# A change to a kernel

A Trainium2 kernel in raw Bass. Each change is traced through the code before it is run; then its result is given, and at the end why.

## The inputs

From the reference program:

~~~python
D_MODEL = 1024
BATCH = 1
SEQ = 512
DEPTH = 1
MIX_WIDTH = D_MODEL
ATT_WIDTH = MIX_WIDTH // 2
ATT_HEAD_DIM = 64
ATT_HEADS = ATT_WIDTH // ATT_HEAD_DIM
ROT_DIM = ATT_HEAD_DIM // 4
ROPE_THETA = 500000.0
MOBA_BLOCK = 256
MOBA_TOPK = 3
Q_CHUNK = 128
MLSTM_WIDTH = MIX_WIDTH - ATT_WIDTH
MLSTM_HEADS = 4
MLSTM_HEAD_DIM = MLSTM_WIDTH // MLSTM_HEADS
MLSTM_CHUNK = 64
CONV_WIDTH = 4
NORM_EPS = 1e-6
IN_SPLITS = (ATT_WIDTH,) * 4 + (MLSTM_WIDTH,) * 5 + (MLSTM_HEADS,) * 2
kernel_name = 'hybrid_moba_mlstm_block'
_drawn_inputs = setup_inputs
def setup_inputs(seed: int = 0) -> dict:
    key = jax.random.key(seed)
    ks = jax.random.split(key, 12)
    f32 = jnp.float32
    nrm = lambda k, shape: jax.random.normal(k, shape, f32)
    in_cols = sum(IN_SPLITS)
    return {
        'x': nrm(ks[0], (BATCH, SEQ, D_MODEL)),
        'pre_norm_g': 1.0 + 0.05 * nrm(ks[1], (DEPTH, D_MODEL)),
        'w_in': nrm(ks[2], (DEPTH, D_MODEL, in_cols)) * D_MODEL ** -0.5,
        'mlstm_i_bias': 0.1 * nrm(ks[3], (DEPTH, MLSTM_HEADS)),
        'mlstm_f_bias': jnp.linspace(3.0, 6.0, MLSTM_HEADS, dtype=f32)[None, :] + 0.01 * nrm(ks[4], (DEPTH, MLSTM_HEADS)),
        'conv_w': nrm(ks[5], (DEPTH, CONV_WIDTH, 2 * MLSTM_WIDTH)) * CONV_WIDTH ** -0.5,
        'conv_b': 0.01 * nrm(ks[6], (DEPTH, 2 * MLSTM_WIDTH)),
        'attn_out_g': 1.0 + 0.05 * nrm(ks[7], (DEPTH, ATT_WIDTH)),
        'mlstm_out_g': 1.0 + 0.05 * nrm(ks[8], (DEPTH, MLSTM_WIDTH)),
        'w_out': nrm(ks[9], (DEPTH, MIX_WIDTH, D_MODEL)) * MIX_WIDTH ** -0.5,
        'post_norm_g': 1.0 + 0.05 * nrm(ks[10], (DEPTH, D_MODEL)),
    }
def setup_inputs(seed=0):
    import zlib
    import numpy as np
    out = dict(_drawn_inputs(seed))
    spreads = {}
    factors = {'mlstm_i_bias': 200.0, 'conv_b': 8.0, 'mlstm_out_g': 12.237, 'attn_out_g': 3.435}
    for name, (base, spread) in spreads.items():
        noise = np.random.default_rng([zlib.crc32(name.encode()), seed]).standard_normal(out[name].shape)
        drawn = base * np.exp(spread * noise) if base else spread * noise
        out[name] = jnp.asarray(drawn.astype(out[name].dtype))
    for name, factor in factors.items():
        out[name] = (out[name] * factor).astype(out[name].dtype)
    return out
~~~

## The kernel

This version passes the check below. Parts that the changes do not touch are left out, as marked.

~~~python
from contextlib import ExitStack
import numpy as np
import concourse.bass as bass
from concourse import mybir
F32 = mybir.dt.float32
F32R = mybir.dt.float32r
ALU = mybir.AluOpType
ACT = mybir.ActivationFunctionType
P = 128
SEQ = 512
D = 1024
NT = SEQ // P
NK = D // P
AW = 512
AH, DH = 8, 64
MH, MD = 4, 128
MV = MD + 2
# ... lines 18 to 26 left out
SLOTS = [("in", "cols", k, MVC) for k in range(NK)]
for _h, _c in enumerate((AZ, AK, AV, AQ)):
    for _m in (MQ, MK):
        SLOTS += [("in", "heads", k, _m + _h * MD) for k in (0, 4)]
    SLOTS += [("in", "cols", k, _c) for k in range(NK)]
for _c in (MZ, MO):
    SLOTS += [("in", "cols", k, _c) for k in range(NK)]
for _r in (4, 0):
    SLOTS += [("out", "cols", _r + k, c * AW) for c in range(2) for k in range(4)]
S_MV, S_AZ, S_AK, S_AV, S_AQ, S_MZ, S_MO, S_OM, S_OA = 0, 12, 24, 36, 48, 56, 64, 72, 80
# ... lines 37 to 42 left out
X_CHUNKS = ((0, 1), (1, 1), (2, 2), (4, 2), (6, 2))
X_OF = [c for c, (_k, _n) in enumerate(X_CHUNKS) for _ in range(_n)]
X_BEFORE = {0: 0, 1: 1, 2: 2, 3: 3, 4: 4}
FIRST_ON_POOL = S_MO
def on_pool(n):
    return n >= FIRST_ON_POOL
R_PRE, R_AG, R_MG, R_CB, R_CW, R_END = 0, 8, 12, 16, 24, 56
F_X = 0
F_E, F_PM, F_ACC, F_U, F_END = 0, 1280, 2304, 4096, 5128
F_SM, F_P, F_YA, F_Y = 0, 1024, 2048, 3072
R_MV, R_QK, R_P, R_KT, R_V, R_SIZE = 0, 4160, 6208, 8768, 12864, 16960
R_PT, R_QT = 0, 4608
P_AT = [0, 512, 896, 1152]
NU = NT * AH
UNITS = [("mv", t) for t in range(NT)]
for _h, _g in enumerate(("az", "ak", "av", "aq")):
    UNITS += [("qk", 2 * _h), ("qk", 2 * _h + 1)] + [(_g, t) for t in range(NT)]
UNITS += [(_g, t) for _g in ("mz", "mo") for t in range(NT)] + [("om", n) for n in range(2 * NT)]
UNIT_SLOT = {("mv", 3): 8, ("az", 3): S_AZ + 8, ("ak", 3): S_AK + 8, ("av", 3): S_AV + 8, ("aq", 3): S_AQ + 8,
             ("mz", 3): S_MZ + 8, ("mo", 3): S_MO + 8, ("om", 3): S_OM + 4, ("om", 7): S_OM + 8}
UNIT_SLOT.update({("qk", n): S_Q[n // 2] + 2 * (n % 2) + 2 for n in range(2 * MH)})
# ... lines 64 to 84 stand in the diff
    for _k in range(NK):
        _at = PART_AT[NK * _n + _k]
        _event(_at, "z_part", _n, _k)
        if _n == NT - 1:
            _event(_at + 1, "cut", S_OM + _k)
    _event(_at + 1, "z", _n)
for _n in range(2 * NT):
    for _k in range(4):
        _at = PART_AT[NT * NK + 4 * _n + _k]
        _event(_at, "om", _n, _k)
# ... lines 95 to 102 stand in the diff
OA_ORDER = ((0, 0, 27), (1, 0, 28), (0, 1, 30), (1, 1, 33), (2, 0, 35), (2, 1, 36), (3, 0, 37), (3, 1, 38))
OA_OF = {(_i, _c): _n for _n, (_i, _c, _at) in enumerate(OA_ORDER)}
# ... lines 105 to 123 stand in the diff
def _sharers():
# ... lines 125 to 143 stand in the diff
    return NT - 1 - u // AH, u % AH
def build(nc, x, pre_g, w_in, i_bias, f_bias, conv_w, conv_b, attn_g, mlstm_g, w_out, post_g, rope, out):
    with ExitStack() as ctx:
        def sb(name, shape, dt=F32):
            return ctx.enter_context(nc.sbuf_tensor(name, shape, dt))
        def sem(name):
            return ctx.enter_context(nc.semaphore(name))
        xT_hi = sb("xT_hi", [P, NK, SEQ], F32R)
        xT_lo = sb("xT_lo", [P, NK, SEQ], F32R)
        w_raw = sb("w_raw", [P, RAW, AW])
        w_hi = sb("w_hi", [P, RING, AW], F32R)
        w_lo = sb("w_lo", [P, RING, AW], F32R)
        farena = sb("farena", [P, F_END])
        rarena = sb("rarena", [P, R_SIZE], F32R)
        silu_az = sb("silu_az", [P, NT, AW])
        gy = sb("gy", [P, 2, NT, AW])
        stage = sb("stage", [P, NT, AW])
        rbc = sb("rbc", [P, SEQ])
        gains = sb("gains", [P, AW])
        ident = sb("ident", [P, P])
        ones = sb("ones", [P, P])
# ... lines 165 to 171 left out
        wg_raw = sb("wg_raw", [P, NK, 8])
        wg_hi = sb("wg_hi", [P, NK, 32], F32R)
        wg_lo = sb("wg_lo", [P, NK, 32], F32R)
# ... lines 175 to 193 left out
        mx = sb("mx", [P, NU])
        rsum = sb("rsum", [P, NU])
        rrec = sb("rrec", [P, NU])
# ... lines 197 to 202 left out
        bank = [ctx.enter_context(nc.psum_tensor(f"bank{i}", [P, 512], F32)) for i in range(8)]
        def f_part(at, *shape):
            n = int(np.prod(shape))
            v = farena[:, at:at + n]
            return v if len(shape) == 1 else v.rearrange("p (a b) -> p a b", a=shape[0]) if len(shape) == 2 \
                else v.rearrange("p (a b c) -> p a b c", a=shape[0], b=shape[1])
        def r_part(at, *shape):
            n = int(np.prod(shape))
            v = rarena[:, at:at + n]
# ... lines 212 to 224 left out
        gate, ym = gy[:, 0], gy[:, 1]
# ... lines 226 to 233 left out
        ya = f_part(F_YA, 2, AW)
# ... lines 235 to 307 left out
        z_done = sem("z_done")
        mz_done = sem("mz_done")
        mz_gated = sem("mz_gated")
# ... lines 311 to 318 left out
        turn_lo = sem("turn_lo")
# ... lines 320 to 333 left out
        masked = sem("masked")
# ... lines 335 to 337 left out
        pt_lo = sem("pt_lo")
# ... lines 339 to 345 left out
        om_done = sem("om_done")
        oa_ps = sem("oa_ps")
        y_done = sem("y_done")
# ... lines 349 to 357 left out
        def projected(eng, *p):
            if p in UNIT_SLOT:
                eng.wait_ge(w_used, UNIT_SLOT[p])
            else:
                eng.wait_ge(proj_ps, sum(1 for q in UNITS[:UNITS.index(p) + 1] if q not in UNIT_SLOT))
        def low_done(eng, n):
            eng.wait_ge(w_lo_done[n % 2], n // 2 + 1)
        def shared(kind, n):
            return bank[SHARED[kind, n][0]]
        def turn_tile(n):
            _, kind, i = TURNS[n]
            return (0, i) if kind == "ym" else (4, NT - 1 - i)
# ... lines 370 to 376 left out
        def _(sp):
# ... lines 378 to 382 left out
            for n, (mat, kind, k, c) in enumerate(SLOTS):
# ... lines 384 to 388 left out
                if kind == "cols":
                    src = w[0, k * P:(k + 1) * P, c:c + AW]
                    dst = w_raw[:, n % RAW, :]
                else:
                    src = w[0, k * P:(k + 4) * P, c:c + MD].rearrange("(k p) c -> p k c", p=P)
                    dst = w_raw[:, n % RAW, :].rearrange("p (k c) -> p k c", k=4)
                sp.dma_start(dst, src).then_inc(raw_in[n % RAW], 16)
                if n == NK - 1:
# ... lines 397 to 402 left out
                if n == S_AV + 4:
# ... lines 404 to 410 left out
            sp.wait_ge(turn_ps, TURN_OF["ya", 1] + 1)
# ... lines 412 to 425 left out
        def _(g):
            def rows_of(p):
                return p.rearrange("o (c p) -> (o c) p", p=P)
            g.memset(ident[:], 0.0).then_inc(cleared, 1)
            g.wait_ge(cleared, 1)
            g.affine_select(out=ident[:], in_=ident[:], compare_op=ALU.not_equal, fill=1.0, base=0,
# ... lines 432 to 454 left out
            def rsqrt(dst, src):
                return g.tensor_tensor(dst, src, mhalf[:, 0:src.shape[1]], ALU.pow)
# ... lines 457 to 476 left out
            def cut(n):
# ... lines 478 to 495 left out
            for b in range(S_MZ + 2, LAST_SLOT + 1):
                cut(b + AHEAD)
                if b == S_MZ + 2:
                    head_rsqrt(2 * MH - 2)
                if b == S_MZ + 4:
                    head_rsqrt(2 * MH - 1)
            def ym_gain(t):
                g.wait_ge(ym_done, 2 * MH)
                g.wait_ge(gain_in, 32)
                g.tensor_tensor(ym[:, t, :], ym[:, t, :], gains[:], ALU.mult).then_inc(ym_gained, 1)
            def ym_gate(t):
                g.wait_ge(mz_gated, t + 1)
                g.wait_ge(ym_gained, t + 1)
                g.tensor_tensor(gate[:, t, :], gate[:, t, :], ym[:, t, :], ALU.mult).then_inc(gate_done, 1)
            def ya_norm(i):
                t = NT - 1 - i
                yv = ya[:, i % 2, :].rearrange("p (h d) -> p h d", h=AH)
                g.wait_ge(rrec_done, i + 1)
                g.wait_ge(ya_summed, 2 * i + 2)
                g.tensor_tensor(yv, yv, rrec[:, AH * i:AH * i + AH].unsqueeze(2).to_broadcast([P, AH, DH]),
                                ALU.mult).then_inc(ya_done, 1)
                g.wait_ge(ya_done, i + 1)
                g.wait_ge(az_gained, t + 1)
                g.tensor_tensor(silu_az[:, t, :], ya[:, i % 2, :], silu_az[:, t, :], ALU.mult).then_inc(ya_gated, 1)
            def y_gain(i, c):
                n = OA_OF[i, c]
                g.wait_ge(post_in, 16)
                g.wait_ge(ssy_done, n + 1)
                g.tensor_tensor(yb[:, i % 2, c * AW:(c + 1) * AW], yb[:, i % 2, c * AW:(c + 1) * AW],
                                post[:, c * AW:(c + 1) * AW], ALU.mult).then_inc(y_gained, 1)
            for s in range(STEPS):
                for kind, what in EVENTS.get(s, ()):
# ... lines 528 to 534 stand in the diff
                        rsqrt(ra[:, i:i + 1], msa[:, i:i + 1]).then_inc(ra_done, 1)
                    elif kind == "y_sq" and i < NT - 1:
                        y_gain(*what)
                    elif kind == "y_fin":
                        g.wait_ge(msy_done, i + 1)
                        rsqrt(ry[:, i:i + 1], msy[:, i:i + 1]).then_inc(ry_done, 1)
                if s < 2:
                    ym_gain(2 * s)
                    ym_gain(2 * s + 1)
                if 3 <= s < 3 + NT:
                    ym_gate(s - 3)
        def az_evac(a, t):
            projected(a, "az", t)
            a.wait_ge(ssx_done, NT)
            a.activation(silu_az[:, t, :], bank[t][:], ACT.Silu, scale=rx[:, t:t + 1]).then_inc(az_done, 1)
        def mz_evac(a, t):
            projected(a, "mz", t)
            a.wait_ge(rx_half_done, 1)
            a.activation(gate[:, t, :], bank[t][:], ACT.Tanh, scale=rx_half[:, t:t + 1]).then_inc(mz_done, 1)
        def z_evac(a, t):
            projected(a, "mo", t)
            a.wait_ge(rx_half_done, 1)
# ... lines 557 to 559 left out
            a.activation(tmp[:, t % 2, :], shared("z", t)[:], ACT.Tanh, scale=rx_half[:, t:t + 1]).then_inc(z_done, 1)
        def om_evac(a, n):
            c, t = n // NT, n % NT
            projected(a, "om", n)
            a.wait_ge(turn_ps, TURN_OF["ym", t] + 1)
            a.wait_ge(ym_gated, t + 1)
            a.activation(y_mlstm[:, c, t, :], shared("om", n)[:], ACT.Copy).then_inc(om_done, 1)
# ... lines 567 to 571 left out
        def _(a):
            def cut(n):
# ... lines 574 to 579 left out
            def x_hi(k):
                a.wait_ge(xt_ps, k + 1)
                a.wait_ge(par_done, 1)
                a.activation(xT_hi[:, k, :], bank[4 + k % 2][:], ACT.Copy, scale=pcol[:, R_PRE + k:R_PRE + k + 1])\
# ... lines 584 to 597 left out
            cut(0)
            x_hi(1)
            cut(1)
            for k in range(2, NK):
                cut(k)
# ... lines 603 to 607 left out
            for n in range(RING, RING + 4):
                cut(n)
# ... lines 610 to 629 left out
                w = SEQ - P * j
                a.wait_ge(pm_done, n + 1)
                if h:
                    a.wait_ge(mpv_ps, 2 * h)
                a.activation(pm_hi[:, P_AT[j]:P_AT[j] + w], pm[:, n % 2, 0:w], ACT.Copy).then_inc(pm_hi_done, 1)
            def k_copy(t):
                projected(a, "ak", t)
                a.activation(keys[:, t, :], bank[t][:], ACT.Copy, scale=rx[:, t:t + 1]).then_inc(k_raw, 1)
            def v_high(t):
                projected(a, "av", t)
                a.activation(v_hl[:, t * AH:(t + 1) * AH, 0:DH], bank[t][:].rearrange("p (h d) -> p h d", h=AH),
                             ACT.Copy, scale=rx[:, t:t + 1]).then_inc(v_hi_done, 1)
            def q_copy(i):
                t = NT - 1 - i
                projected(a, "aq", i)
                a.wait_ge(kt_ps, NT)
                a.activation(queries[:, i, :], bank[i][:], ACT.Copy, scale=rx[:, t:t + 1]).then_inc(q_raw, 1)
            def q_high(i):
                a.wait_ge(qt_ps, i + 1)
                a.activation(qT[:, 2 * i, :], bank[4 + i % 2][:], ACT.Copy).then_inc(qt_hi, 1)
            def turn_high(n):
# ... lines 651 to 657 stand in the diff
                    cut(b + AHEAD - 2)
                    cut(b + AHEAD - 1)
                if b == S_MZ + 1:
                    for i in range(NT):
                        q_copy(i)
                cut(b + AHEAD)
                if b == S_QK:
                    a.wait_ge(onep_done, 1)
                    a.activation(rows[0], rows[2], ACT.Ln).then_inc(ln_done, 1)
                if b == S_QK + 7:
                    a.wait_ge(aT_done, 1)
                    a.activation(emt[:], bank[6][:, 0:NT * 32].rearrange("p (t c) -> p t c", t=NT)[:, :, 16:16 + MH],
                                 ACT.Exp).then_inc(emt_done, 1)
                for h in range(MH):
                    if b - 2 in PE_ST and PE_ST[b - 2][0] == h:
                        pm_high(*PE_ST[b - 2])
                    for c in range(2):
                        if b == S_Q[h] + 2 * c + 5:
                            conv_silu(2 * h + c)
                        if b == ST_AT[h] + c:
                            decays(h, 2 * c)
                            decays(h, 2 * c + 1)
                for c in range(2):
                    for t in (2 * c, 2 * c + 1):
                        if b == S_AK - 3 + c:
                            az_evac(a, t)
                        if b == S_AV - 3 + c:
                            k_copy(t)
                        if b == S_AQ - 3 + c:
# ... lines 687 to 694 stand in the diff
                for kind, done in (("ya", ssa_done), ("y", ssy_done)):
                    if squares[kind]:
                        a.wait_ge(done, squares[kind])
            def exp_of(s):
                n = (unit(s)[0] + 1) * P
                a.wait_ge(masked, s + 1)
                if s >= 2:
                    a.wait_ge(pt_ps, s - 1)
                a.activation(prob[:, s % 2, 0:n], sm[:, s % 2, 0:n], ACT.Exp, scale=-1.0, bias=mx[:, s:s + 1],
                             accum_out=rsum[:, s:s + 1]).then_inc(prob_done, 1)
            def pt_high(u):
                n = (unit(u)[0] + 1) * P
                a.wait_ge(pt_ps, u + 1)
                if u >= 2:
                    a.wait_ge(pv_ps, u - 1)
                a.activation(pT[:, 2 * (u % 2), 0:n], bank[4 + u % 2][:, 0:n], ACT.Copy).then_inc(pt_hi, 1)
            for s in range(STEPS):
                events = EVENTS.get(s, ())
                for kind, what in events:
                    if kind == "mz":
                        mz_evac(a, *what)
                    elif kind == "z":
                        z_evac(a, *what)
                    elif kind == "om_out":
                        om_evac(a, *what)
                    elif kind == "cut":
                        cut(*what)
                if LAG_T <= s < NU + LAG_T:
                    pt_high(s - LAG_T)
                if s < NU:
                    exp_of(s)
# ... lines 726 to 734 stand in the diff
                        junk_free()
                        squares["ya"] += 1
                        a.activation(gains[:], ya[:, i % 2, :], ACT.Square,
                                     accum_out=ssa[:, i:i + 1]).then_inc(ssa_done, 1)
                    elif kind == "y_sq":
                        i, c = what
                        a.wait_ge(y_done, OA_OF[i, c] + 1)
                        junk_free()
                        squares["y"] += 1
                        a.activation(gains[:], yb[:, i % 2, c * AW:(c + 1) * AW], ACT.Square,
                                     accum_out=ssy[:, 2 * i + c:2 * i + c + 1]).then_inc(ssy_done, 1)
        @block.vector
        def _(v):
            links = [0]
            def link(ins):
                links[0] += 1
                ins.then_inc(vchain, 1)
                v.wait_ge(vchain, links[0])
            def f32(ap):
                return ap.bitcast(F32)
            def cut(n):
# ... lines 756 to 769 left out
            def x_low(k):
                v.wait_ge(xt_hi, k + 1)
                v.scalar_tensor_tensor(out=xT_lo[:, k, :], in0=bank[4 + k % 2][:],
                                       scalar=pcol[:, R_PRE + k:R_PRE + k + 1], in1=f32(xT_hi[:, k, :]), op0=ALU.mult,
                                       op1=ALU.subtract).then_inc(xt_lo, 1)
            x_low(0)
            cut(0)
            x_low(1)
            cut(1)
            for k in range(2, NK):
                cut(k)
# ... lines 781 to 783 left out
            for q in range(2):
                raw = wg_raw[:, :, 4 * q:4 * q + 4].unsqueeze(2).to_broadcast([P, NK, NT, MH])
# ... lines 786 to 798 left out
            for t in range(NT):
                v.tensor_scalar(rbc[:, t * P:(t + 1) * P], ident[:], rx[:, t:t + 1], None,
                                ALU.mult).then_inc(diag_done, 1)
            cut(RING)
            cut(RING + 1)
# ... lines 804 to 814 left out
            cut(RING + 2)
            cut(RING + 3)
# ... lines 817 to 876 left out
            def pm_low(h, j):
# ... lines 878 to 880 left out
                part = (slice(None), slice(P_AT[j], P_AT[j] + w))
                v.tensor_tensor(pm_lo[part], pm[:, n % 2, 0:w], f32(pm_hi[part]), ALU.subtract).then_inc(pm_lo_done, 1)
# ... lines 883 to 902 left out
            def head_norm(n):
# ... lines 904 to 907 left out
                for q in range(2):
                    ins = v.tensor_scalar(ym[:, t0 + q, h * MD:(h + 1) * MD], pv[:, q, 0:MD], mva[:, q, 0:1],
                                          hsc[:, q:q + 1], ALU.subtract, ALU.mult)
                ins.then_inc(ym_done, 1)
            def rope(buf, t):
                xs = buf.rearrange("p (h d) -> p h d", h=AH)
                ra_, rb = (rtmp[:, q, :].rearrange("p (h d) -> p h d", h=AH) for q in range(2))
                def table(at, n):
                    return rope_sb[:, t, at:at + n].unsqueeze(1).to_broadcast([P, AH, n])
# ... lines 917 to 920 left out
            def kt_low(t):
                part = (slice(None), slice(None), slice(t * P, (t + 1) * P))
                v.wait_ge(kt_hi, t + 1)
                v.tensor_tensor(kT_lo[part], bank[4 + t % 2][:].rearrange("p (k c) -> p k c", k=4), f32(kT_hi[part]),
                                ALU.subtract).then_inc(kt_lo, 1)
            def v_low(t):
                part = v_hl[:, t * AH:(t + 1) * AH]
                v.wait_ge(v_hi_done, t + 1)
                v.scalar_tensor_tensor(out=part[:, :, DH:], in0=bank[t][:].rearrange("p (h d) -> p h d", h=AH),
                                       scalar=rx[:, t:t + 1], in1=f32(part[:, :, 0:DH]), op0=ALU.mult,
# ... lines 931 to 943 left out
            def q_low(i):
                v.wait_ge(qt_hi, i + 1)
                v.tensor_tensor(qT[:, 2 * i + 1, :], bank[4 + i % 2][:], f32(qT[:, 2 * i, :]),
                                ALU.subtract).then_inc(qt_lo, 1)
            for b in range(S_QK, LAST_SLOT + 1):
                if b == S_QK:
                    cut(b + AHEAD - 2)
                    cut(b + AHEAD - 1)
                if b - 2 in PE_ST:
                    weighted(*PE_ST[b - 2])
                cut(b + AHEAD)
# ... lines 955 to 963 left out
                        .then_inc(aT_done, 1)
                if b - 3 in PE_ST:
                    pm_low(*PE_ST[b - 3])
                if b - 3 in PE_PV:
                    head_norm(2 * PE_PV[b - 3][0] + PE_PV[b - 3][1])
                if b - 2 in PE_PV:
                    head_stats(2 * PE_PV[b - 2][0] + PE_PV[b - 2][1])
                for h in range(MH):
                    for c in range(2):
                        if b == S_Q[h] + 2 * c + 6:
                            qk_low(2 * h + c)
                        if b == S_Q[h] + 2 * c + 3:
                            conv_in(2 * h + c)
                            conv(2 * h + c)
                for c in range(2):
                    if b == S_AQ - 3 + c:
                        v_low(2 * c)
                        v_low(2 * c + 1)
                if S_AV - 2 <= b < S_AV - 2 + NT:
                    k_rope(b - S_AV + 2)
                if KT_AT + 2 <= b < KT_AT + 2 + NT:
# ... lines 985 to 997 stand in the diff
                v.scalar_tensor_tensor(out=gate[:, t, :], in0=gate[:, t, :], scalar=1.0, in1=bank[t][:], op0=ALU.add,
                                       op1=ALU.mult).then_inc(mz_gated, 1)
            def z_gate(t):
                v.wait_ge(z_done, t + 1)
                v.wait_ge(gate_done, t + 1)
                v.scalar_tensor_tensor(out=ym[:, t, :], in0=tmp[:, t % 2, :], scalar=1.0, in1=gate[:, t, :], op0=ALU.add,
                                       op1=ALU.mult).then_inc(ym_gated, 1)
            def ya_half(i, q):
                v.wait_ge(pv_ps, AH * i + 4 * q + 4)
                if i >= 2:
                    v.wait_ge(ssa_done, i - 1)
                    v.wait_ge(ya_gated, i - 1)
                v.tensor_reduce(ya[:, i % 2, :].rearrange("p (h d) -> p h d", h=AH)[:, 4 * q:4 * q + 4, :],
                                bank[2 + q][:].rearrange("p (h a d) -> p h d a", h=4, a=2), mybir.AxisListType.X,
                                ALU.add).then_inc(ya_summed, 1)
            def mask(s):
                n = (unit(s)[0] + 1) * P
                v.wait_ge(score_ps, s + 1)
                if s >= 2:
                    v.wait_ge(prob_done, s - 1)
                v.tensor_tensor_reduce(sm[:, s % 2, 0:n], bank[6 + s % 2][:, 0:n], causal[:, SEQ - n:], -Q_SCALE,
                                       BIG, ALU.add, ALU.min, mx[:, s:s + 1]).then_inc(masked, 1)
            def pt_low(u):
                n = (unit(u)[0] + 1) * P
                v.wait_ge(pt_hi, u + 1)
                v.tensor_tensor(pT[:, 2 * (u % 2) + 1, 0:n], bank[4 + u % 2][:, 0:n], f32(pT[:, 2 * (u % 2), 0:n]),
                                ALU.subtract).then_inc(pt_lo, 1)
            def ya_whole(i):
# ... lines 1026 to 1032 stand in the diff
                yv = ya[:, i % 2, :].rearrange("p (h d) -> p h d", h=AH)
                v.tensor_tensor(yv, yv, rrec[:, AH * i:AH * i + AH].unsqueeze(2).to_broadcast([P, AH, DH]),
                                ALU.mult).then_inc(ya_done, 1)
                v.wait_ge(ya_done, i + 1)
                v.wait_ge(az_gained, NT - i)
                v.tensor_tensor(silu_az[:, t, :], ya[:, i % 2, :], silu_az[:, t, :], ALU.mult).then_inc(ya_gated, 1)
            def ya_scale(i):
                v.wait_ge(ssa_done, i + 1)
                v.tensor_scalar(msa[:, i:i + 1], ssa[:, i:i + 1], 1.0 / AW, EPS, ALU.mult, ALU.add).then_inc(msa_done, 1)
            def y_sum(i, c):
                n, cols = OA_OF[i, c], slice(c * AW, (c + 1) * AW)
                v.wait_ge(oa_ps, n + 1)
                v.wait_ge(om_done, 2 * NT)
                v.wait_ge(ra_done, i + 1)
                if i >= 2:
                    v.wait_ge(out_ready, 2 * (i - 1))
                v.scalar_tensor_tensor(out=yb[:, i % 2, cols], in0=shared("oa", n)[:], scalar=ra[:, i:i + 1],
                                       in1=y_mlstm[:, c, NT - 1 - i, :], op0=ALU.mult, op1=ALU.add).then_inc(y_done, 1)
                if i == NT - 1:
                    v.wait_ge(y_done, n + 1)
                    v.wait_ge(post_in, 16)
                    v.wait_ge(ym_gated, NT)
                    v.tensor_tensor(yg[:, cols], yb[:, i % 2, cols], post[:, cols], ALU.mult).then_inc(y_gained, 1)
            def y_mean(i):
                v.wait_ge(ssy_done, OA_OF[i, 1] + 1)
                link(v.tensor_scalar(msy[:, i:i + 1], ssy[:, 2 * i:2 * i + 1], ssy[:, 2 * i + 1:2 * i + 2], 1.0 / D,
                                     ALU.add, ALU.mult))
                v.tensor_scalar(msy[:, i:i + 1], msy[:, i:i + 1], EPS, None, ALU.add).then_inc(msy_done, 1)
            def y_out(i):
                v.wait_ge(ry_done, i + 1)
                v.wait_ge(xr_in[i], 16)
                v.wait_ge(y_gained, OA_OF[i, 1] + 1)
                for c in range(2):
                    cols = slice(c * AW, (c + 1) * AW)
                    v.scalar_tensor_tensor(out=xr[i][:, cols], in0=(yg if i == NT - 1 else yb[:, i % 2])[:, cols],
                                           scalar=ry[:, i:i + 1], in1=xr[i][:, cols], op0=ALU.mult,
                                           op1=ALU.add).then_inc(out_ready, 1)
            for s in range(STEPS):
                events = EVENTS.get(s, ())
                if s < NU:
                    mask(s)
                for kind, what in events:
                    if kind == "mz":
                        mz_gate(*what)
                    elif kind == "z":
                        z_gate(*what)
                if LAG_T <= s < NU + LAG_T:
                    pt_low(s - LAG_T)
# ... lines 1081 to 1088 stand in the diff
                    elif kind == "ya":
                        ya_whole(*what)
                    elif kind == "ya_ms":
                        ya_scale(*what)
                    elif kind == "y":
                        y_sum(*what)
                    elif kind == "y_fin":
                        y_mean(*what)
                    elif kind == "y_end":
                        y_out(*what)
        @block.tensor
        def _(pe):
            def product(o, hi, lo, m_hi, m_lo, start, stop):
                pe.matmul(o, hi, m_hi, start=start, stop=False)
                pe.matmul(o, hi, m_lo, start=False, stop=False)
                return pe.matmul(o, lo, m_hi, start=False, stop=stop)
            def x_part(k, t):
                cols = slice(t * P, (t + 1) * P)
                return xT_hi[:, k, cols], xT_lo[:, k, cols]
            def w_part(n, cols=slice(0, AW)):
                return w_hi[:, n % RING, cols], w_lo[:, n % RING, cols]
            pe.wait_ge(ident_done, 1)
            pe.wait_ge(par_in, 16)
            pe.transpose(bank[6][:, 0:R_AG], prow[:], ident[0:R_AG, 0:R_AG]).then_inc(par_ps, 1)
            def turn_x(k):
# ... lines 1114 to 1116 left out
                for t in range(NT):
                    mm = pe.transpose(bank[4 + k % 2][:, t * P:(t + 1) * P], x_sb[:, t, k * P:(k + 1) * P], ident[:])
                mm.then_inc(xt_ps, 1)
            def by_slot(n, k, nk, part, free):
                low_done(pe, n)
                for t in range(NT):
                    if k == 0:
                        free(t)
                    mm = product(bank[t][:], *part(k, t), *w_part(n), k == 0, k == nk - 1)
                    if k == nk - 1 and t < NT - 1:
                        mm.then_inc(proj_ps, 1)
                mm.then_inc(w_used, 1)
            def mv_slot(k):
                pe.wait_ge(xt_lo, k + 1)
                by_slot(k, k, NK, x_part, lambda t: None)
            def gate_rows_of():
                pe.wait_ge(wg_done, 2)
                pe.wait_ge(xt_lo, NK)
                for k in range(NK):
                    mm = product(bank[7][0:32, :], wg_hi[:, k, :], wg_lo[:, k, :], xT_hi[:, k, :], xT_lo[:, k, :],
                                 k == 0, k == NK - 1)
                mm.then_inc(gate_ps, 1)
            def parameter_cols():
                pe.wait_ge(par2_in, 64)
                pe.wait_ge(par_done, 1)
                pe.transpose(bank[6][:, 0:R_END - R_AG], prow2[:], ident[0:R_END - R_AG, 0:R_END - R_AG])\
                    .then_inc(par2_ps, 1)
            def bias_cols():
                pe.wait_ge(par_done, 2)
                pe.wait_ge(bias32_done, 2)
                for q in range(2):
                    mm = pe.transpose(bank[6][0:16, q * P:(q + 1) * P], bias32[:, 16 * q:16 * q + 16], ident[:])
                mm.then_inc(bias_ps, 1)
            def rx_rows():
                pe.wait_ge(consts, 1)
                pe.wait_ge(xt_lo, NK)
                for t in range(NT):
                    pe.wait_ge(diag_done, t + 1)
                    mm = pe.matmul(bank[5][:, t * P:(t + 1) * P], ones[:], rbc[:, t * P:(t + 1) * P], start=True,
                                   stop=True)
                mm.then_inc(rbc_ps, 1)
            def gate_cols():
                pe.wait_ge(grows_done, 1)
                for t in range(NT):
                    pe.transpose(bank[6][:, 32 * t:32 * t + 16], rows[5][:, t * P:(t + 1) * P], ident[0:16, 0:16])
                    mm = pe.transpose(bank[6][:, 32 * t + 16:32 * t + 32], rows[0][:, t * P:(t + 1) * P],
                                      ident[0:16, 0:16])
                mm.then_inc(gcol_ps, 1)
            def head_scores(h, j):
# ... lines 1166 to 1173 left out
                src = slice(j * P, (j + 1) * P)
                product(bank[6][:, 0:SEQ - j * P], qk_hi[:, 1, src], qk_lo[:, 1, src],
                        qk_hi[:, 0, j * P:], qk_lo[:, 0, j * P:], True, True).then_inc(st_ps, 1)
            def head_values(h, half):
# ... lines 1178 to 1182 left out
                for q in range(2):
                    t = 2 * half + q
                    for j in range(t + 1):
                        w = slice(P_AT[j] + (t - j) * P, P_AT[j] + (t - j + 1) * P)
                        mm = product(bank[7 - half][:, MV * q:MV * (q + 1)], pm_hi[:, w], pm_lo[:, w],
                                     mv_hi[:, j, h, :], mv_lo[:, j, h, :], j == 0, j == t)
                mm.then_inc(mpv_ps, 1)
# ... lines 1190 to 1197 left out
            for k in range(2, NK):
# ... lines 1199 to 1204 left out
            mv_slot(NK - 1)
            pe.wait_ge(gate_sb, 1)
            pe.matmul(bank[7][0:16, :], ident[0:32, 16:32], gate_rows, start=True, stop=True).then_inc(fgate_ps, 1)
            def qk_slot(b, n, first):
                low_done(pe, b)
                if first:
                    if n == 0:
                        pe.wait_ge(xt_lo, NK)
                    elif n == 1:
# ... lines 1214 to 1218 left out
                for kk in range(4):
                    k = 4 * (not first) + kk
                    mm = product(bank[4 + n % 2][:], *w_part(b, slice(kk * P, (kk + 1) * P)), xT_hi[:, k, :],
                                 xT_lo[:, k, :], k == 0, k == NK - 1)
                mm.then_inc(w_used, 1)
            def turn_k(t):
# ... lines 1225 to 1229 left out
                for k in range(4):
                    mm = pe.transpose(bank[4 + t % 2][:, k * P:(k + 1) * P], keys[:, t, k * P:(k + 1) * P], ident[:])
                mm.then_inc(kt_ps, 1)
            def turn_q(i):
# ... lines 1234 to 1238 left out
                for k in range(4):
                    mm = pe.transpose(bank[4 + i % 2][:, k * P:(k + 1) * P], queries[:, i, k * P:(k + 1) * P], ident[:])
                mm.then_inc(qt_ps, 1)
            def mz_slot(b):
                by_slot(b, b - S_MZ, NK, x_part, lambda t: pe.wait_ge(q_raw, t + 1))
            for b in range(S_QK, LAST_SLOT):
                if b < S_MZ and (b - S_QK) % 12 < 4:
                    n = 2 * ((b - S_QK) // 12) + (b - S_QK) % 12 // 2
                    qk_slot(b, n, b % 2 == 0)
                elif b < S_AK:
                    by_slot(b, b - S_AZ, NK, x_part, lambda t: pe.wait_ge(mv_lo_done, t + 1))
                elif b < S_AV:
                    by_slot(b, b - S_AK, NK, x_part, lambda t: pe.wait_ge(az_done, t + 1))
                elif b < S_AQ:
                    by_slot(b, b - S_AV, NK, x_part, lambda t: pe.wait_ge(k_raw, t + 1))
                elif b < S_MZ:
                    by_slot(b, b - S_AQ, NK, lambda k, i: x_part(k, NT - 1 - i), lambda i: pe.wait_ge(v_lo_done, i + 1))
                else:
                    mz_slot(b)
                if b == S_QK + 5:
                    gate_cols()
                mlstm(b)
                if KT_AT <= b < KT_AT + NT:
                    turn_k(b - KT_AT)
                if QT_AT <= b < QT_AT + NT:
# ... lines 1264 to 1270 stand in the diff
                    low_done(pe, slot)
                if k == 0:
                    shared_free("z", n)
                mm = product(shared("z", n)[:], *x_part(k, t), *w_part(slot), k == 0, k == NK - 1)
                if t == NT - 1:
                    mm.then_inc(w_used, 1)
                elif k == NK - 1:
                    mm.then_inc(proj_ps, 1)
            def om_part(n, k):
                t, slot = n % NT, S_OM + 4 * (n // NT) + k
                pe.wait_ge(turn_lo, TURN_OF["ym", t] + 1)
                low_done(pe, slot)
                if k == 0:
                    shared_free("om", n)
                mm = product(shared("om", n)[:], *x_part(k, t), *w_part(slot), k == 0, k == 3)
                if t == NT - 1:
                    mm.then_inc(w_used, 1)
                elif k == 3:
                    mm.then_inc(proj_ps, 1)
# ... lines 1290 to 1299 stand in the diff
                pe.wait_ge(turn_lo, TURN_OF["ya", i] + 1)
                low_done(pe, S_OA + k)
                if kk == 0:
                    shared_free("oa", OA_OF[i, c])
                mm = product(shared("oa", OA_OF[i, c])[:], *x_part(4 + kk, NT - 1 - i), *w_part(S_OA + k), kk == 0,
                             kk == 3)
                if kk == 3:
                    mm.then_inc(oa_ps, 1)
            def pair_scores(s):
                t, h = unit(s)
                i, n = s // AH, (t + 1) * P
                pe.wait_ge(qt_lo, i + 1)
                if s < 2:
# ... lines 1313 to 1318 stand in the diff
                    for q, half in enumerate(rows_of):
                        lhs = qT[half, 2 * i + (step == 2), cols]
                        keys_of = kT_lo if step == 1 else kT_hi
                        mm = pe.matmul(bank[6 + q][:, 0:n], lhs, keys_of[half, h // 2, 0:n], start=step == 0,
                                       stop=step == 2)
                        if step == 2:
                            mm.then_inc(score_ps, 1)
            for s in range(STEPS):
                events = EVENTS.get(s, ())
                if s < NU and s % 2 == 0:
                    pair_scores(s)
                u = s - LAG_T
                if 0 <= u < NU:
                    t, h = unit(u)
                    pe.wait_ge(prob_done, u + 1)
                    if u >= 2:
                        pe.wait_ge(pt_lo, u - 1)
                    else:
                        pe.wait_ge(qt_lo, NT)
                    for j in range(t + 1):
                        mm = pe.transpose(bank[4 + u % 2][:, j * P:(j + 1) * P], prob[:, u % 2, j * P:(j + 1) * P],
                                          ident[:])
                    mm.then_inc(pt_ps, 1)
                for kind, what in events:
                    if kind == "turn":
                        turn(*what)
                for kind, what in events:
                    if kind == "slot":
                        mz_slot(*what)
                    elif kind == "q_T":
                        turn_q(*what)
                    elif kind == "z_part":
                        z_part(*what)
                    elif kind == "om":
                        om_part(*what)
                    elif kind == "oa":
                        oa(*what)
                u = s - LAG_PV
                if 0 <= u < NU:
                    t, h = unit(u)
                    pe.wait_ge(pt_lo, u + 1)
                    pe.wait_ge(v_lo_done, NT)
                    if u == 0:
                        pe.wait_ge(mz_gated, NT)
                    if h % 4 == 0 and u >= AH:
                        pe.wait_ge(ya_summed, 2 * (u // AH) - 1 + h // 4)
                    for j in range(t + 1):
                        cols = slice(j * P, (j + 1) * P)
                        for q in range(2):
                            mm = pe.matmul(bank[2 + h // 4][:, h % 4 * P:(h % 4 + 1) * P], pT[:, 2 * (u % 2) + q, cols],
                                           v_hl[:, j * AH + h, :], start=j + q == 0, stop=j == t and q == 1)
                    mm.then_inc(pv_ps, 1)
# ... lines 1371 to 1388 left out
~~~

## The check

Each version is built for the chip and then run in the instruction-level simulator with its race detector on. The run must end, and the outputs must be finite and agree with the reference within bounds. A version can fail by a data race, a semaphore race, a deadlock, NaN or inf, wrong values, a read of memory that it has not written, or a refusal by the build. The simulator fills memory that was never written with NaN and refuses most reads of bytes that still belong to an earlier tile.

## Change 1, to the kernel above

~~~diff
--- before.py
+++ after.py
@@ -64,21 +64,22 @@
 ST_AT = [S_Q[h] + (10, 8, 8, 8)[h] for h in range(MH)]
 PE_ST = {ST_AT[h] + j: (h, j) for h in range(MH) for j in range(NT)}
 PE_PV = {ST_AT[h] + NT + 2 * q: (h, q) for h in range(MH) for q in range(2)}
-KT_AT, QT_AT = S_AV + 1, S_MZ + 4
+KT_AT, QT_AT = S_AV + 1, S_MZ + 3
 LAST_SLOT = S_MO - 2
 LAG_T, LAG_PV = 2, 3
 EVENTS = {}
-PRIORITY = ("mz", "z", "om_out", "cut", "slot", "z_part", "om", "oa", "q_T", "ya_half", "ya", "ya_sq", "ya_ms", "y_sq",
-            "y_fin", "y_end", "y", "turn")
+PRIORITY = ("mz", "mz_late", "z", "om_out", "cut", "slot", "z_part", "om", "oa", "q_T", "q_out", "ya_half", "y", "ya", "y_sq", "ya_sq",
+            "ya_ms", "y_fin", "y_end", "turn")
 def _event(step, kind, *what):
     EVENTS.setdefault(step, []).append((kind, what))
 for _n in range(2):
     _event(_n, "slot", LAST_SLOT + _n)
-    _event(_n, "q_T", 2 + _n)
+    _event(_n, "q_out", 2 + _n)
+_event(0, "q_T", 3)
 for _n in range(3):
     _event(_n, "cut", LAST_SLOT + AHEAD + 1 + _n)
 for _t in range(NT):
-    _event(2 + _t // 2, "mz", _t)
+    _event(1 + _t // 2, "mz" if _t >= 2 else "mz_late", _t)
 PART_AT = [s for s in range(2, 18) for _ in range(2)] + [s for s in range(18, 22) for _ in range(3)] + [
     s for s in range(22, 27) for _ in range(4)]
 for _n in range(NT):
@@ -95,8 +96,9 @@
         if _n % NT == NT - 1:
             _event(_at + 1, "cut", S_OA + 4 * (_n // NT) + _k)
     _event(_at + 1, "om_out", _n)
-TURNS = sorted([(PART_AT[NK * _t + NK - 1] + 3, "ym", _t) for _t in range(NT)] + [(21, "ya", 0), (24, "ya", 1),
-                                                                                  (30, "ya", 2), (36, "ya", 3)])
+TURNS = sorted([(PART_AT[NK * _t + NK - 1] + 4, "ym", _t) for _t in range(NT)] + [(23, "ya", 0), (25, "ya", 1),
+                                                                                  (31, "ya", 2), (36, "ya", 3)])
+TURN_BANK = 6
 TURN_OF = {_turn[1:]: _n for _n, _turn in enumerate(TURNS)}
 for _n, _turn in enumerate(TURNS):
     _event(_turn[0], "turn", _n)
@@ -105,19 +107,18 @@
 for _i, _c, _at in OA_ORDER:
     for _k in range(4):
         _event(_at, "oa", _i, 4 * _c + _k)
-    _late = int(_at < NU + LAG_PV)
-    _event(_at + _late, "y", _i, _c)
-    _event(_at + _late, "y_sq", _i, _c)
-    if _c:
-        _event(_at + _late + 1, "y_fin", _i)
-        _event(_at + 2 * _late + 1, "y_end", _i)
+    _event(_at + int(_at < 35), "y", _i, _c)
+    _event(_at + 1, "y_sq", _i, _c)
+for _i, (_mean, _end) in enumerate(((33, 35), (36, 37), (38, 38), (39, 39))):
+    _event(_mean, "y_fin", _i)
+    _event(_end, "y_end", _i)
 for _i in range(NT):
     _s = AH * _i + AH - 1 + LAG_PV
     _late = int(_i < NT - 1)
     _event(_s - 3, "ya_half", _i)
     _event(_s + _late, "ya", _i)
-    _event(_s + 2 * _late, "ya_sq", _i)
-    _event(_s + 1 + 2 * _late, "ya_ms", _i)
+    _event(_s + 2 + 2 * _late, "ya_sq", _i)
+    _event(_s + 3 + 2 * _late, "ya_ms", _i)
 STEPS = max(EVENTS) + 1
 for _s in EVENTS:
     EVENTS[_s].sort(key=lambda e: PRIORITY.index(e[0]))
@@ -125,19 +126,14 @@
     where, last, now = {}, {0: ("mz", 0), 1: ("mz", 1)}, 1
     starts = {"z_part": "z", "om": "om", "oa": "oa"}
     for s in range(STEPS):
-        turned = False
-        events = EVENTS.get(s, ())
-        for kind, what in [e for e in events if e[0] == "turn"] + [e for e in events if e[0] in starts]:
-            if kind == "turn":
-                user, at, turned = (kind, what[0]), 1 - now, True
-            elif what[-1] % (NK if kind == "z_part" else 4) == 0:
+        for kind, what in [e for e in EVENTS.get(s, ()) if e[0] in starts]:
+            if what[-1] % (NK if kind == "z_part" else 4) == 0:
                 user = (starts[kind], OA_OF[what[0], what[1] // 4] if kind == "oa" else what[0])
-                now = at = now if turned else 1 - now
-                turned = False
-            else:
-                continue
-            where[user] = (at, last[at])
-            last[at] = user
+                if user == ("oa", OA_OF[NT - 1, 0]):
+                    last.update({4: ("pt", NU - 2), 5: ("pt", NU - 1)})
+                now = 1 - now % 4 + 4 * (user[0] == "oa" and user[1] >= OA_OF[NT - 1, 0])
+                where[user] = (now, last[now])
+                last[now] = user
     return where
 SHARED = _sharers()
 def unit(u):
@@ -528,7 +524,7 @@
                     i = what[0]
                     if kind == "cut":
                         cut(i)
-                    elif kind == "ya" and i < NT - 1:
+                    elif kind == "ya" and i < NT - 2:
                         ya_norm(i)
                     elif kind == "ya_ms":
                         g.wait_ge(msa_done, i + 1)
@@ -651,7 +647,7 @@
                 k, t = turn_tile(n)
                 a.wait_ge(turn_ps, n + 1)
                 projected(a, "mo", t)
-                a.activation(xT_hi[:, k:k + 4, t * P:(t + 1) * P], shared("turn", n)[:].rearrange("p (k c) -> p k c", k=4),
+                a.activation(xT_hi[:, k:k + 4, t * P:(t + 1) * P], bank[TURN_BANK][:].rearrange("p (k c) -> p k c", k=4),
                              ACT.Copy).then_inc(turn_hi, 1)
             for b in range(S_QK, LAST_SLOT + 1):
                 if b == S_QK:
@@ -687,8 +683,8 @@
                             v_high(t)
                 if KT_AT + 2 <= b < KT_AT + 2 + NT:
                     kt_high(a, b - KT_AT - 2)
-                if QT_AT + 1 <= b:
-                    q_high(b - QT_AT - 1)
+                if QT_AT + 2 <= b:
+                    q_high(b - QT_AT - 2)
             squares = {"ya": 0, "y": 0}
             def junk_free():
                 a.wait_ge(ym_gained, NT)
@@ -726,9 +722,11 @@
                 for kind, what in events:
                     if kind == "turn":
                         turn_high(*what)
+                    elif kind == "mz_late":
+                        mz_evac(a, *what)
                 for kind, what in events:
                     i = what[0]
-                    if kind == "q_T":
+                    if kind == "q_out":
                         q_high(i)
                     elif kind == "ya_sq":
                         a.wait_ge(ya_done, i + 1)
@@ -985,13 +983,13 @@
                     kt_low(b - KT_AT - 2)
                 if S_MZ + 2 <= b < S_MZ + 2 + NT:
                     q_rope(b - S_MZ - 2)
-                if QT_AT + 1 <= b:
-                    q_low(b - QT_AT - 1)
+                if QT_AT + 2 <= b:
+                    q_low(b - QT_AT - 2)
             def turn(n):
                 k, t = turn_tile(n)
                 part = (slice(None), slice(k, k + 4), slice(t * P, (t + 1) * P))
                 v.wait_ge(turn_hi, n + 1)
-                v.tensor_tensor(xT_lo[part], shared("turn", n)[:].rearrange("p (k c) -> p k c", k=4), f32(xT_hi[part]),
+                v.tensor_tensor(xT_lo[part], bank[TURN_BANK][:].rearrange("p (k c) -> p k c", k=4), f32(xT_hi[part]),
                                 ALU.subtract).then_inc(turn_lo, 1)
             def mz_gate(t):
                 v.wait_ge(mz_done, t + 1)
@@ -1026,7 +1024,7 @@
                 t = NT - 1 - i
                 ya_half(i, 1)
                 v.reciprocal(rrec[:, AH * i:AH * i + AH], rsum[:, AH * i:AH * i + AH]).then_inc(rrec_done, 1)
-                if i < NT - 1:
+                if i < NT - 2:
                     return
                 v.wait_ge(rrec_done, i + 1)
                 v.wait_ge(ya_summed, 2 * i + 2)
@@ -1081,8 +1079,10 @@
                 for kind, what in events:
                     if kind == "turn":
                         turn(*what)
+                    elif kind == "mz_late":
+                        mz_gate(*what)
                 for kind, what in events:
-                    if kind == "q_T":
+                    if kind == "q_out":
                         q_low(*what)
                     elif kind == "ya_half":
                         ya_half(*what, 0)
@@ -1264,7 +1264,7 @@
                     turn_q(b - QT_AT)
             def shared_free(kind, n):
                 before, m = SHARED[kind, n][1]
-                pe.wait_ge({"mz": mz_gated, "z": z_done, "om": om_done, "oa": y_done, "turn": turn_lo}[before], m + 1)
+                pe.wait_ge({"mz": mz_gated, "z": z_done, "om": om_done, "oa": y_done, "pt": pt_lo}[before], m + 1)
             def z_part(n, k):
                 t, slot = n, S_MO + k
                 if t == 0:
@@ -1290,10 +1290,10 @@
             def turn(n):
                 _, kind, i = TURNS[n]
                 pe.wait_ge(ym_gated if kind == "ym" else ya_gated, i + 1)
-                shared_free("turn", n)
+                pe.wait_ge(masked, min(TURNS[n][0], NU))
                 src = ym[:, i] if kind == "ym" else silu_az[:, NT - 1 - i]
                 for k in range(4):
-                    mm = pe.transpose(shared("turn", n)[:, k * P:(k + 1) * P], src[:, k * P:(k + 1) * P], ident[:])
+                    mm = pe.transpose(bank[TURN_BANK][:, k * P:(k + 1) * P], src[:, k * P:(k + 1) * P], ident[:])
                 mm.then_inc(turn_ps, 1)
             def oa(i, k):
                 c, kk = k // 4, k % 4
@@ -1313,6 +1313,7 @@
                     pe.wait_ge(ym_done, 2 * MH)
                 else:
                     pe.wait_ge(masked, s)
+                    pe.wait_ge(turn_lo, sum(1 for turn_at in TURNS if turn_at[0] < s))
                 cols = slice(h // 2 * P, (h // 2 + 1) * P)
                 rows_of = [slice(0, DH), slice(DH, 2 * DH)]
                 for step in range(3):
~~~

### Trace

1. Hunks in order.
   - Constants: `QT_AT` 60→59; `PRIORITY` reordered with "y" now ahead of "ya", "ya_ms", "y_fin" and "y_end"; "q_out" and "mz_late" added; mz events one step earlier.
   - `TURNS` moved; `TURN_BANK = 6`.
   - "y_sq", "y_fin", "y_end", "ya_sq", "ya_ms" steps changed.
   - `_sharers`: turns dropped; the last two oa groups go to banks 4 and 5.
   - Pool: `ya_norm` only for i<2.
   - ACT: turn reads bank 6; `q_high` offset; mz_late and q_out handled.
   - Vector: the same, and `ya_whole` goes on for i≥2.
   - PE: `shared_free` map gains "pt"; `turn` waits on `masked`; `pair_scores` waits on `turn_lo`.

2. Query transposes. The PE loop ends at b=61, so `turn_q` runs 0, 1, 2 at b=59, 60, 61, and event `q_T` 3 runs at step 0. ACT and Vector loops reach b=62: `q_high`/`q_low` run 0 and 1 at b=61, 62, then q_out 2 and 3 at steps 0 and 1. Each index is met once and in order. Waits inside `turn_q` are left out and unchanged. `q_rope` runs at b=58..61, one slot before each transpose needs it.

3. mz. Slot 63 is multiplied by PE at step 1. ACT step 1 does `exp_of(1)`, then `mz_evac` 0, 1, then `q_high(3)`; Vector mirrors it. PE has nothing at step 1 that waits for them. At step 2, z 0 needs `mz_gated` ≥ 1, given by Vector step 1. PV for u=0 at step 3 needs `mz_gated` 4, given at Vector step 2, whose `mask(2)` needs the scores PE issues first in step 2. No cycle here.

4. Turns on bank 6. ym turns: `PART_AT` of the last z part is 5, 9, 13, 17, plus 4 gives 9, 13, 17, 21; ya turns are 23, 25, 31, 36. Does a turn overwrite an unread score? For odd T the last bank 6 score is T-1, and `pe.wait_ge(masked, min(TURNS[n][0], NU))` asks for T masks, which includes it. T=36 asks for 32, all masks. The next scores at T+1 wait for `turn_lo` of every turn with a step below s, and `turn_lo` follows `turn_hi`. Both readers are covered.

5. Shared banks. z 0..3 take banks 0,1,0,1; om 0..7 take 0,1,...; oa 0..5 take 0,1,0,1,0,1. om 2 starts at step 20 and needs `om_done` 1, evacuated at ACT step 20 before its exp; PE needs nothing later from ACT. For oa 6, `now` is 1, so 1-1+4 = 4 with ("pt",30), a wait for `pt_lo` ≥ 31; oa 7 gets 5 with ("pt",31), `pt_lo` ≥ 32. The last transposes into banks 4 and 5 are u=30 and 31, read by ACT before `pt_lo`. These are free at steps 37 and 38.

6. `ya_gated` now comes from Pool (0,1) and Vector (2,3). Could Vector's increment satisfy PE's wait for 2? PE waits for 2 in turn ya 1 at step 25, before the scores of step 26; Vector reaches ya 2 at step 27, after `mask(26)` has waited on those scores. The increments are ordered.

7. Vector's y events. `_event(_at + int(_at < 35), "y", ...)` with OA_ORDER steps 27, 28, 30, 33, 35, 36, 37, 38 gives y at 28, 29, 31, 34, 35, 36, 37, 38. y_fin falls at 33, 36, 38, 39; y_end at 35, 37, 38, 39.

8. yb has two buffers, so `y_sum` has `if i >= 2: v.wait_ge(out_ready, 2 * (i - 1))`. At step 35 Vector runs y(2,0): this waits for `out_ready` ≥ 2. Who supplies it? The printed increments are the two in `y_out`, on Vector, and the first call is `y_end` 0, also at step 35. Does y_end come first within the step? The events are sorted by `PRIORITY.index`, where "y" has place after "ya_half" and "y_end" is later, just before "turn". Vector's single `for kind, what in events` loop therefore issues `y_sum(2, 0)` first. Its wait stands ahead of `y_out(0)` on the same in-order queue; `out_ready` is still 0. In the earlier version y_end 0 was at 30+3 = 33 and "y" was sorted after "y_end", so the wait was met.

9. Could a left-out line increment `out_ready`? The earlier version counted exactly two per row block, so a further increment would spoil that count. An independent cycle settles it anyway: y(3,0) at 37 waits for `ra_done` ≥ 4. That needs Pool's rsqrt for i=3 after `msa_done` 4, from `ya_scale(3)`. ya_ms for i=3 is at `_s + 3` = 34+3 = 37, and "ya_ms" sorts after "y". Vector waits for what it issues later. y_end 1 at 37 against `out_ready` 4 is a third instance.

10. Is anything met before step 35? y(0,0) at 28 needs `ra_done` 1, from ya_ms 0 at 10+5 = 15. y(1,0) at 29 needs 2, from step 23. ya_half 2 at step 23 needs `ssa_done` 1 (ACT step 14) and `ya_gated` 1 (Pool step 11). ya_half 3 at 31 needs `ssa_done` 2 (step 22) and `ya_gated` 2. y_fin 0 at 33 needs `ssy_done` 3, from y_sq at 31. All are satisfied, so the run gets to step 35.

11. Weighing: the printed accesses before step 35 are ordered by their waits. At step 35 Vector waits for its own later `y_out(0)` on every schedule, and step 37 holds two more such waits. The forecast is a deadlock, found when the simulator stops.

Verdict before the run: it deadlocks (chance of passing: 3 in 100).

### Result

The version deadlocked.

~~~text
DeadlockException: Deadlock detected!
simulate(): machine quiescent with 8 timeline(s) still parked — deadlock:
  Core 0: DVE waits for an instruction of its own.
  Core 0: DVE is stuck at I-2314 (TensorScalarPtr, kernel.py:1047): out_ready (Sem221) is 0 and must be >= 2. DVE I-2318 (TensorScalarPtr, kernel.py:1065) would add 1, but comes 2 instructions after this wait, on the same engine; 7 more instructions would add to it.
  Core 0: PL is stuck at I-477 (TensorTensor, kernel.py:520): ssy_done (Sem213) is 4 and must be >= 5. ACT I-1299 (Activation, kernel.py:742) would add 1, but comes 2 instructions after I-1297, where ACT is stuck; 3 more instructions would add to it.
  Core 0: ACT is stuck at I-1297 (EventSemaphore, just before kernel.py:742): y_done (Sem212) is 4 and must be >= 5. DVE I-2314 (TensorScalarPtr, kernel.py:1047) would add 1, but DVE is stuck at it; 3 more instructions would add to it.
  Core 0: PE is stuck at I-4592 (EventSemaphore, just before kernel.py:1102): turn_lo (Sem183) is 7 and must be >= 8. DVE I-2321 (TensorTensor, kernel.py:992) would add 1, but comes 4 instructions after I-2314, where DVE is stuck.
  Core 0: SP is stuck at I-246 (DMACopy, kernel.py:371): out_ready (Sem221) is 0 and must be >= 1. DVE I-2318 (TensorScalarPtr, kernel.py:1065) would add 1, but comes 2 instructions after I-2314, where DVE is stuck; 7 more instructions would add to it.
~~~

## Trying a fix

Steps 8 and 9 found it: DVE I-2314 needs `out_ready` 2 but precedes I-2318. "y" must follow "ya_ms" and "y_end". `y_gained` also needs ordering: `y_sum(3, 0)` at 37 now precedes `y_out(2)` at 38, and its increment could replace Pool's sixth.

~~~diff
--- before.py
+++ after.py
@@ -69,6 +69,6 @@
 LAG_T, LAG_PV = 2, 3
 EVENTS = {}
-PRIORITY = ("mz", "mz_late", "z", "om_out", "cut", "slot", "z_part", "om", "oa", "q_T", "q_out", "ya_half", "y", "ya", "y_sq", "ya_sq",
-            "ya_ms", "y_fin", "y_end", "turn")
+PRIORITY = ("mz", "mz_late", "z", "om_out", "cut", "slot", "z_part", "om", "oa", "q_T", "q_out", "ya_half", "ya", "y_sq", "ya_sq",
+            "ya_ms", "y_fin", "y_end", "y", "turn")
 def _event(step, kind, *what):
     EVENTS.setdefault(step, []).append((kind, what))
@@ -1051,4 +1051,5 @@
                     v.wait_ge(post_in, 16)
                     v.wait_ge(ym_gated, NT)
+                    v.wait_ge(y_gained, n)
                     v.tensor_tensor(yg[:, cols], yb[:, i % 2, cols], post[:, cols], ALU.mult).then_inc(y_gained, 1)
             def y_mean(i):
~~~

At step 35 `y_out(0)` now precedes `y_sum(2, 0)`; at step 37 `ya_scale(3)` and `y_out(1)` precede `y_sum(3, 0)`. The new wait for six gains needs Pool's `y_gain(2, 1)`, fed by ACT's square at step 37 and Vector's sum at step 36, so it closes no cycle. The later increments then follow the six that `y_out(2)` counts. The risk is a race in left-out code that the deadlock hid. Chance of passing: 82 in 100.

The patched version passed the check.

The run confirms that the patched order ends without deadlock or reported race; it was not run on a chip. The sort hunk cures the fault and gives up "y" ahead of "ya". "must follow" is too strong: earlier steps in `((33, 35), ...)` and for `ya_ms` 3 would also do. "could replace Pool's sixth" is false, and so is "needs ordering". `y_sum(3, 0)` itself waits for `ra_done` 4, whose rsqrt stands behind `y_gain(2, 1)` in Pool's queue at step 37, so its increment comes after all six. `y_out(2)` also waits first for `ry_done` 3, which comes behind `y_gain(2, 1)` too. By that queue order the `y_gained` wait is redundant; neither hunk was run without the other.

## Why change 1 failed

The deciding rule comes from the code and the message: an instruction never starts if the count it waits for can be reached only by increments from instructions behind it in its own in-order stream. Before the change, `y_end` 0 stood at 30 + 2 + 1 = 33, ahead of `y_sum(2, 0)` at 35, and `ya_ms` 3 at 35 and `y_end` 1 at 33 + 2 + 1 = 36 stood ahead of `y_sum(3, 0)` at 37. Those steps alone met the waits for `out_ready` and `ra_done`; "y" was also sorted behind these kinds within a step. The Trainium skill's VectorE queue is strict FIFO, so a chip would hang too.

The trace in hindsight. The forecast was right, and step 8 decided it. Its word "single" is wrong: Vector goes over `events` in three loops per step, but "y" and "y_end" share the last one, so the conclusion stands. Step 9's argument that `out_ready` has no further producer leaned on the earlier version's count; the message settles it with 1 + 7 = 8 increments, two for each of four row blocks. Step 9's two further cycles at step 37 recount correctly (34 + 3 = 37 for `ya_ms` 3, `y_end` 1 at 37). The first run never reached them, and the patched version has neither, since "y" now sorts behind both events. Step 2 left the unprinted waits of `turn_q` open, and the results show only that they stopped neither run.

To carry over. When a change reorders event priorities or moves event steps on an in-order engine, list for each wait the step and the place within the step of its producer, especially where both are on the same engine and a double buffer is being released.
